# Two-layer encoder with adaptive modulation, dilated attention, pooling and gated FFN

A Trainium2 kernel in Tile, and a series of changes to it. Each change is traced through the code, then its result is given.

The kernel runs two encoder layers over 512 tokens of width 1024. `Net.chunks` lists the weight chunks in order of use; `chunk` loads each one over the SP queue into a `raw` tile, and `split` or `first_high` cuts it into a float32r high and low part, so that TensorE builds near-fp32 products from three matmuls in PSUM. Attention heads and modulation rows are generators that `slot` steps between projections, and `tail` interleaves residual matmuls with four layer-norm chains by a script string. Tiles share slots by tag, with six `raw`, eight `w` and 24 `g` slots and the PSUM banks `mm`, `s` and `pt`. Tile adds every semaphore, and the code under `tc.manual_schedule()` fixes the order of issue.

## The inputs

The reference program's inputs, by name, type and shape:

~~~text
x: float32 [1, 512, 1024]
c: float32 [1, 1024]
w_ada: float32 [2, 1024, 6144]
b_ada: float32 [2, 6144]
w_in: float32 [2, 1024, 7168]
w_pool_mix: float32 [2, 4, 128, 128]
pool_scale: float32 [2, 512]
w_att_out: float32 [2, 512, 1024]
w_pool_out: float32 [2, 512, 1024]
w_o: float32 [2, 1024, 1024]
ln1_g: float32 [2, 1024]
ln1_b: float32 [2, 1024]
w_ffn_in: float32 [2, 1024, 5632]
w_ffn_out: float32 [2, 2816, 1024]
ln2_g: float32 [2, 1024]
ln2_b: float32 [2, 1024]
~~~

## The kernel

This version passes the check below.

~~~python
import math
from contextlib import ExitStack
import numpy as np
import concourse.bacc as bacc
import concourse.bass as bass
import concourse.tile as tile
from concourse import mybir
from concourse._compat import with_exitstack
from concourse.bass_utils import run_bass_kernel_spmd
F32 = mybir.dt.float32
F32R = mybir.dt.float32r
AF = mybir.ActivationFunctionType
ALU = mybir.AluOpType
D = 1024
S = 512
L = 2
HD = 64
NH = 8
NG = 3
RATES = (1, 4, 16)
SPAN = 64
ATT = NH * HD
WINDOWS = (2, 4, 8, 16)
DFF = 2816
P = 128
KD = D // P
KF = DFF // P
NT = S // P
ALPHA = (2 * L) ** 0.25
EPS = 1e-5
NEG = -1e30
NRES = 5
TAIL_MIX = "g0x8 g1 c0 g1x2 c0x4 g1x5 g2 c1 g2 c1x2 c0 c1 g2 c0 c1 g2x5 c0x2 c1 c2 c1 g3 c0 g3 c1 c2 g3 c2 hx2 g3 h c2 c1 c2 g3 c1 g3x2 h g3 c3x3 h nx2 c2 c3 h c2 c3 c2x2 nx5 c2 nx2 c3 n c3x3 nx2 c3"
TAIL_FFN = "g0 h g1 g0x3 h g0 c0 g2 c0 h c0 g1 h g1x3 g2 c0 c1 g2 c1 g3x2 c1 g2 c0 g2 c1 h c0 h c2 g3 c0x2 h g3x2 c0x2 h c2x2 nx2 c1x2 c2x2 nx2 c2 c1x2 c3 c1 c3x2 c1 c3 n c3 c2x3 n c2 nx3 c3 n c3x4 nx6"
TAIL_END = "g0x5 c0x2 g1x5 c0x2 c1x2 g2x5 c1x2 c2x2 e3 c2x2 c3x4"
NBR = 3
POOL_V = "01111100"
POOL_F = "111111"
NW = 8
def slope(g, h):
    return 2.0 ** (-8.0 * (8 * g + h + 1) / 24.0)
class Net:
    def __init__(self, ctx, tc, a):
        self.tc = tc
        self.nc = tc.nc
        self.a = a
        pool = lambda name, bufs, **k: ctx.enter_context(tc.tile_pool(name=name, bufs=bufs, **k))
        self.cst = pool("cst", 1)
        self.sb = pool("sb", 1)
        self.ps = pool("ps", 1, space=bass.MemoryType.PSUM)
        self.dr = pool("dr", 1, space=bass.MemoryType.DRAM)
        self.n = 0
        self.plan = self.chunks()
        self.raws, self.ready = {}, {}
        self.pos = 0
        self.attn, self.ada, self.later = [], [], []
        self.gate = [[] for _ in range(2 * L)]
        self.scaled = set()
    def chunks(self):
        a, out = self.a, []
        res = lambda k: "w" if k < 4 else "g"
        for l in range(L):
            out += [(a["w_in"][l, k], res(k) if l == 0 else res(7 - k), -1 if POOL_V[k] == "1" else None) for k in range(KD)]
            out += [(a["w_in"][l, k], "w") for k in range(8, 12)]
            out += [(a["w_in"][l, k], "w") for k in range(36, 40)]
            out += [(a["w_in"][l, k], "w") for k in range(12, 36)]
            for m in range(8):
                if m % 2 == 0:
                    out.append((a["w_pool_out"][l, m // 2], "w"))
                out.append((a["w_in"][l, 48 + m], "w"))
            for m in range(8):
                if m % 2 == 0:
                    out.append((a["w_att_out"][l, m // 2], "w"))
                out.append((a["w_in"][l, 40 + m], "w"))
            out += [(a["w_o"][l, k], "w" if 3 <= k < 7 else "g", 2 * l) for k in range(KD)]
            out += [(a["w_ffn_in"][l, m], "w" if m < 4 or m >= 2 * NBR else "g", -1 if m < 2 * NBR and POOL_F[m] == "1" else None) for m in range(2 * KF)]
            out += [(a["w_ffn_out"][l, k], res(k - KF + NRES) if k >= KF - NRES else "w", 2 * l + 1) for k in range(KF)]
        return out
    def prefetch(self, loads, splits, scales=None):
        n = len(self.plan)
        scales = max(splits, scales or splits)
        loads = max(loads, scales)
        info = lambda i: (self.plan[i] + (None,))[2]
        for i in range(min(n, self.pos + loads)):
            if i not in self.raws and i not in self.ready:
                self.raws[i] = self.chunk(self.plan[i][0])
        for i in range(min(n, self.pos + scales)):
            if i in self.raws and i not in self.scaled and info(i) is not None and info(i) >= 0:
                assert not self.ada
                self.scaled.add(i)
                self.nc.gpsimd.tensor_mul(self.raws[i], self.raws[i], self.gate[info(i)][0])
        for i in range(min(n, self.pos + splits)):
            if i not in self.ready:
                raw = self.raws.pop(i)
                if self.plan[i][1] == "w":
                    hi, lo = (self.t("w", [P, D], F32R, NW) for _ in range(2))
                else:
                    hi, lo = self.g([P, D], F32R), self.g([P, D], F32R)
                self.split(hi, lo, raw, info(i) == -1)
                self.ready[i] = (hi, lo)
    def weights(self, loads=7, splits=3):
        self.prefetch(max(loads, 1), max(splits, 1), loads - 1)
        w = self.ready[self.pos]
        self.ready[self.pos] = True
        self.pos += 1
        return w
    def defer(self, n, fn):
        self.later.append([n, fn])
    def slot(self):
        due, keep = [], []
        for e in self.later:
            e[0] -= 1
            (due if e[0] <= 0 else keep).append(e)
        self.later = keep
        self.attn = [g for g in self.attn[::-1] if next(g, True) is None][::-1]
        for e in due:
            e[1]()
        while self.ada:
            if next(self.ada[0], True) is None:
                break
            self.ada.pop(0)
    def drain(self):
        while self.later or self.attn or self.ada:
            self.slot()
    def name(self, s):
        self.n += 1
        return f"{s}_{self.n}"
    def t(self, tag, shape, dt, bufs):
        return self.sb.tile(shape, dt, tag=tag, name=self.name(tag), bufs=bufs)
    def g(self, shape=(P, 2, S), dt=F32):
        return self.t("g", list(shape), dt, 24)
    def bank(self, tag="mm"):
        return self.ps.tile([P, S], F32, tag=tag, name=self.name(tag), bufs={"mm": 4, "s": 2, "pt": 2}[tag])
    def consts(self):
        nc, a = self.nc, self.a
        self.ident = self.cst.tile([P, P], F32, name="ident")
        self.eps = self.cst.tile([P, 1], F32, name="eps")
        self.silc = self.cst.tile([P, D], F32, name="silc")
        self.tab = self.cst.tile([P, 4, 256], F32, name="tab")
        self.qsc = self.cst.tile([P, 8], F32, name="qsc")
        self.edge = self.cst.tile([P, 4, 2, 8], F32, name="edge")
        self.bcol = self.cst.tile([P, L, 48], F32, name="bcol")
        self.pcol = self.cst.tile([P, L, 4], F32, name="pcol")
        self.mod = self.cst.tile([P, L, 48], F32, name="modc")
        one = self.cst.tile([P, P + 48], F32, name="one")[:, 0:P]
        row = self.g([1, D])
        nc.vector.memset(self.eps, EPS)
        nc.vector.memset(one, 1.0)
        nc.scalar.dma_start(out=row, in_=a["c"])
        nc.gpsimd.dma_start(out=self.ident, in_=a["k_ident"])
        nc.gpsimd.dma_start(out=self.bcol, in_=a["b_col"])
        b1 = self.bcol[:, :, 0:32].rearrange("p l (k e) -> p l k e", e=2)[:, :, :, 1]
        for b in (b1, self.bcol[:, :, 32:48]):
            nc.gpsimd.tensor_scalar(b, b, 1.0, None, op0=ALU.add)
        nc.scalar.activation(row, row, AF.Silu)
        nc.scalar.activation(self.t("nm", [P, 1], F32, 4), self.eps, AF.Sqrt)
        self.one = one
        self.sbank = [self.bank() for _ in range(2)]
        for hf in range(2):
            nc.tensor.matmul(self.sbank[hf], lhsT=one[0:1], rhs=row[:, hf * S : hf * S + S], start=True, stop=True)
    def warm(self, n):
        for _ in range(n):
            self.nc.tensor.matmul(self.bank()[:, 0:P], lhsT=self.one, rhs=self.one, start=True, stop=True)
    def more_consts(self):
        nc, a = self.nc, self.a
        nc.gpsimd.dma_start(out=self.qsc, in_=a["k_qsc"])
        nc.gpsimd.dma_start(out=self.tab, in_=a["k_tab"])
        nc.gpsimd.dma_start(out=self.edge, in_=a["k_edge"])
        nc.gpsimd.dma_start(out=self.pcol, in_=a["p_col"])
    def chunk(self, src):
        raw = self.t("raw", [P, D], F32, 6)
        self.nc.sync.dma_start(out=raw, in_=src)
        return raw
    def split(self, dst_hi, dst_lo, src, pool=False):
        self.nc.scalar.copy(dst_hi, src)
        (self.nc.gpsimd if pool else self.nc.vector).tensor_sub(dst_lo, src, dst_hi.bitcast(F32))
    def ada_load(self, l, m):
        return self.chunk(self.a["w_ada"][l, m])
    def ada_part(self, l, m, raw):
        self.nc.vector.scalar_tensor_tensor(raw, raw, 1.0, self.silc, op0=ALU.mult, op1=ALU.mult, accum_out=self.mod[:, l, m : m + 1])
    def ada_bias(self, l, m, n):
        c = slice(m, m + n)
        self.nc.vector.tensor_add(self.mod[:, l, c], self.mod[:, l, c], self.bcol[:, l, c])
    def ada_run(self, lc, mc, lg, mg, out):
        nc = self.nc
        cols = [(lc, mc + i) for i in range(16)] if lc < L else []
        jobs = cols + [(lg, mg + i) for i in range(KD)]
        raws = {}
        for i in range(len(jobs) + 1):
            if i < len(jobs):
                raws[i] = self.ada_load(*jobs[i])
            if i >= 1:
                self.ada_part(*jobs[i - 1], raws.pop(i - 1))
            if i and i == len(cols):
                self.ada_bias(lc, mc, 16)
            yield
        self.ada_bias(lg, mg, KD)
        yield
        yield
        pt = self.bank("pt")
        nc.tensor.transpose(pt[0:KD, 0:P], self.mod[:, lg, mg : mg + KD], self.ident)
        gr = self.t("gr", [KD, P], F32, 1)
        nc.vector.tensor_copy(gr, pt[0:KD, 0:P])
        d = self.dr.tile([1, D], F32, tag="dg", name=self.name("dg"), bufs=2)
        nc.gpsimd.dma_start(out=d.rearrange("o (k p) -> (o k) p", k=KD), in_=gr)
        row = self.g([P, D])
        nc.gpsimd.dma_start(out=row, in_=d.broadcast_to([P, D]))
        out.append(row)
    def mm3(self, out, whi, wlo, xhi, xlo, first, last):
        mm = self.nc.tensor.matmul
        mm(out, lhsT=whi, rhs=xhi, start=first, stop=False)
        mm(out, lhsT=whi, rhs=xlo, start=False, stop=False)
        mm(out, lhsT=wlo, rhs=xhi, start=False, stop=last)
    def proj(self, out, w, x, ks, woff=0, cols=slice(None), ends=None):
        hi, lo = w
        a, b = ends or (ks[0], ks[-1])
        for k in ks:
            o = woff + k * P
            xk = x(k)
            self.mm3(out[:, cols], hi[:, o : o + P], lo[:, o : o + P], xk[:, 0, cols], xk[:, 1, cols], k == a, k == b)
    def rstd(self, ss, n=1, scale=1.0 / D):
        nc = self.nc
        r = self.t("rs", [P, n], F32, 4)
        ve = self.t("ve", [P, n], F32, 4)
        tmp = self.t("nt", [P, n], F32, 4)
        nc.scalar.activation(r, ss, AF.Sqrt, bias=self.eps, scale=scale)
        nc.vector.tensor_scalar(ve, ss, -0.5 * scale, -0.5 * EPS, op0=ALU.mult, op1=ALU.add)
        nc.vector.reciprocal(r, r)
        if n == 1:
            nc.vector.tensor_scalar(tmp, r, ve, r, op0=ALU.mult, op1=ALU.mult)
            nc.vector.tensor_scalar(r, tmp, 1.5, r, op0=ALU.add, op1=ALU.mult)
        else:
            nc.vector.tensor_mul(tmp, r, ve)
            nc.vector.tensor_mul(tmp, tmp, r)
            nc.vector.scalar_tensor_tensor(r, tmp, 1.5, r, op0=ALU.add, op1=ALU.mult)
        return r
    def new_h(self):
        self.hA = [self.t("h", [P, 4, 2, S], F32R, 2) for _ in range(2)]
    def h(self, k):
        return self.hA[k // 4][:, k % 4]
    def h_turn(self, hn):
        nc = self.nc
        pbs = []
        for b in range(2):
            pb = self.bank("s")
            for i in range(4):
                k = 4 * b + i
                nc.tensor.transpose(pb[:, i * P : i * P + P], hn[:, k * P : k * P + P], self.ident)
            pbs.append(pb)
        return pbs
    def first_h(self):
        nc = self.nc
        xin = self.a["x"].rearrange("(r i) d -> r i d", r=NT)
        xs = [self.g([P, D]) for _ in range(NT)]
        for t in range(NT):
            nc.sync.dma_start(out=xs[t], in_=xin[t])
        hnT = [self.g([P, 2, S]) for _ in range(4)]
        hs = [self.g([P, D]) for _ in range(NT)]
        self.araw = {}
        self.first_ada(0, 0)
        self.prefetch(1, 0)
        self.first_ada(1, 0)
        mv = self.t("mv4", [P, 80 + 2 * NT], F32, 1)[:, 0 : 2 * NT].rearrange("p (t e) -> p t e", e=2)
        nm = self.t("nm4", [P, NT], F32, 1)
        rs = {}
        def stat(t):
            st = self.t("bst", [P, 2, 6], F32, 2)
            for i in range(2):
                nc.vector.bn_stats(out=st[:, i, :], in_=xs[t][:, i * S : i * S + S])
            nc.vector.bn_aggr(out=mv[:, t], in_=st)
        def stat_act(t):
            ns = self.t("nm", [P, 1], F32, 4)
            nc.scalar.activation(hs[t], xs[t], AF.Identity, scale=1.0 / D, accum_out=mv[:, t, 0:1])
            nc.scalar.activation(ns, mv[:, t, 0:1], AF.Copy, scale=-(D ** -0.5))
            nc.scalar.activation(hs[t], xs[t], AF.Square, bias=ns, scale=D ** -0.5, accum_out=mv[:, t, 1:2])
        def root(t):
            nc.vector.tensor_scalar(nm[:, t : t + 2], mv[:, t : t + 2, 0], -1.0, None, op0=ALU.mult)
            rs[t // 2] = self.rstd(mv[:, t : t + 2, 1], 2, 1.0)
        def norm(t, eng):
            r = rs[t // 2][:, t % 2 : t % 2 + 1]
            eng.tensor_scalar(hs[t], xs[t], nm[:, t : t + 1], r, op0=ALU.add, op1=ALU.mult)
        late = []
        def turn(t, rest=()):
            for b in range(2):
                pb = self.bank("pt" if b else "s")
                for i in range(4):
                    k = 4 * b + i
                    nc.tensor.transpose(pb[:, i * P : i * P + P], hs[t][:, k * P : k * P + P], self.ident)
                for i in range(2):
                    o = hnT[2 * b + i][:, :, t * P : t * P + P]
                    s = pb[:, i * 2 * P : (i + 1) * 2 * P].rearrange("p (a n) -> p a n", a=2)
                    if (b, i) in rest:
                        late.append((o, s))
                    else:
                        nc.scalar.copy(o, s)
        def silc(hf):
            nc.scalar.copy(self.silc[:, hf * S : hf * S + S], self.sbank[hf])
        stat(0)
        stat(1)
        root(0)
        norm(0, nc.gpsimd)
        norm(1, nc.gpsimd)
        stat_act(2)
        silc(0)
        stat(3)
        root(2)
        silc(1)
        norm(2, nc.vector)
        norm(3, nc.gpsimd)
        turn(0)
        turn(1)
        self.first_ada(0, 1)
        turn(2)
        turn(3, ((0, 1), (1, 0), (1, 1)))
        self.warm(9)
        return hnT, late
    def first_ada(self, k, stage):
        if stage == 0:
            self.araw[k] = [self.ada_load(0, 2 * k + c) for c in range(2)]
        else:
            for c in range(2):
                self.ada_part(0, 2 * k + c, self.araw[k][c])
            self.ada_bias(0, 2 * k, 2)
    def first_mod(self, hnT, k):
        src = hnT[k // 2][:, k % 2, :]
        sh, sc = (self.mod[:, 0, 2 * k + e : 2 * k + e + 1] for e in range(2))
        self.nc.scalar.activation(src, src, AF.Identity, bias=sh, scale=sc)
        self.nc.scalar.copy(self.h(k)[:, 0, :], src)
    def first_low(self, hnT, k):
        hh, src = self.h(k), hnT[k // 2][:, k % 2, :]
        self.nc.vector.tensor_sub(hh[:, 1, :], src, hh[:, 0, :].bitcast(F32))
    def first_high(self, k):
        raw = self.raws.pop(k)
        if self.plan[k][1] == "w":
            hi, lo = (self.t("w", [P, D], F32R, NW) for _ in range(2))
        else:
            hi, lo = self.g([P, D], F32R), self.g([P, D], F32R)
        self.nc.scalar.copy(hi, raw)
        self.ready[k] = (hi, lo)
        return lambda: self.nc.vector.tensor_sub(lo, raw, hi.bitcast(F32))
    def values(self, l, hnT, late=()):
        nc = self.nc
        self.vb = [self.g([P, 2, S]) for _ in range(NT)]
        w, pv = {}, {}
        def part(k, p, g, steps=(0, 1, 2)):
            hh, tk, c = self.h(k), slice(p * P, p * P + P), slice(g * S, g * S + S)
            for i in steps:
                hi, wi = ((0, 0), (1, 0), (0, 1))[i]
                nc.tensor.matmul(pv[p, g], lhsT=hh[:, hi, tk], rhs=w[k][wi][:, c], start=k == 0 and i == 0, stop=k == KD - 1 and i == 2)
        def done(p, g):
            if (p + g) % 2:
                nc.vector.tensor_copy(self.vb[p][:, g, :], pv[p, g])
            else:
                nc.scalar.copy(self.vb[p][:, g, :], pv[p, g])
        if hnT is not None:
            first = [(p, g) for g in range(2) for p in range(NT)][:7]
            for (p, g), tag in zip(first, ["mm"] * 4 + ["s"] * 2 + ["pt"]):
                pv[p, g] = self.bank(tag)
            self.raws[1] = self.chunk(self.plan[1][0])
            low = self.first_high(0)
            self.first_mod(hnT, 0)
            for o, i in late:
                nc.vector.tensor_copy(o, i)
            self.first_low(hnT, 0)
            low()
            for k in range(KD):
                if k + 1 < KD:
                    if k + 2 < KD:
                        self.first_ada(k + 2, 0)
                        self.raws[k + 2] = self.chunk(self.plan[k + 2][0])
                    low = self.first_high(k + 1)
                    self.first_ada(k + 1, 1)
                    self.first_mod(hnT, k + 1)
                    low()
                    self.first_low(hnT, k + 1)
                w[k] = self.ready[k]
                self.ready[k] = True
                self.pos += 1
                for i in range(3):
                    for p, g in first:
                        part(k, p, g, (i,))
            for p, g in first:
                done(p, g)
            rest = [(3, 1)]
        else:
            rest = [(p, g) for p in range(NT) for g in range(2)]
        for p, g in rest:
            pv[p, g] = self.bank("pt" if p in (0, 3) else "mm")
            for k in range(KD):
                if k not in w:
                    w[k] = self.weights(4, 1)
                part(k, p, g)
                if hnT is None and k % 4 == 3:
                    yield
            if (p, g) == (3, 1):
                self.prefetch(4, 2)
            done(p, g)
        self.vs = [self.g([P, 2, S]) for _ in range(3)]
        def shifted(j, vp):
            for b, tag in enumerate(("s", "pt")):
                sh = range(4) if b == 0 else range(4, 5)
                pt = self.bank(tag)
                for i, s in enumerate(sh):
                    nc.tensor.transpose(pt[:, i * P : i * P + P], vp[:, s].rearrange("d u c -> d (u c)"), self.ident)
                for i, s in enumerate(sh):
                    o = self.vs[s // 2][:, s % 2, j * P : j * P + P]
                    if i % 2:
                        nc.scalar.copy(o, pt[:, i * P : i * P + P])
                    else:
                        nc.vector.tensor_copy(o, pt[:, i * P : i * P + P])
        for j in range(4):
            self.slot()
            pb = self.bank()
            self.proj(pb, self.weights(), self.h, range(KD))
            self.defer(2, lambda j=j, vp=self.padded(pb): shifted(j, vp))
    def padded(self, pb):
        nc = self.nc
        vp = self.t("kp", [P, 5, 8, 16], F32, 5)
        src = pb.rearrange("d (c u t) -> d t u c", c=16, u=8)
        nc.gpsimd.memset(vp[:, 0, 0:4], 0.0)
        nc.gpsimd.memset(vp[:, 4, 4:8], 0.0)
        nc.scalar.copy(vp[:, 0:4, 4:8], src[:, :, 0:4])
        nc.vector.tensor_copy(vp[:, 1:5, 0:4], src[:, :, 4:8])
        return vp
    def stacked(self, full, his, los):
        nc = self.nc
        sides = (slice(0, 64), slice(64, 128))
        for h, hs in enumerate(sides):
            nc.scalar.copy(his[h][hs], full[hs])
        for h, hs in enumerate(sides):
            nc.vector.tensor_sub(los[h], full[hs], his[h][hs].bitcast(F32))
    def key_tiles(self, pb):
        full = self.padded(pb)
        ks = [self.t("kp", [P, 5, 8, 16], F32R, 5) for _ in range(4)]
        self.stacked(full, ks, (ks[2][0:64], ks[3][64:128]))
        for k in (ks[0], ks[2]):
            self.nc.gpsimd.tensor_copy(k[64:128], k[0:64].bitcast(F32))
        for k in (ks[1], ks[3]):
            self.nc.gpsimd.tensor_copy(k[0:64], k[64:128].bitcast(F32))
        return ks
    def query_tiles(self, pb, j):
        full = self.t("q0", [P, S], F32, 2)
        o = full.rearrange("d (t c) -> d t c", t=4)
        self.nc.scalar.activation(o, pb.rearrange("d (c t) -> d t c", t=4), AF.Copy, scale=self.qsc[:, j : j + 1])
        q = self.g([P, 2, S], F32R)
        self.stacked(full, (q[:, 0], q[:, 1]), (q[64:128, 0], q[0:64, 1]))
        return q
    def pair_queries(self, pb, sc):
        q = self.g([P, 2, S], F32R)
        self.nc.scalar.activation(q[:, 0], pb, AF.Copy, scale=sc)
        self.nc.vector.scalar_tensor_tensor(q[:, 1], pb, sc, q[:, 0].bitcast(F32), op0=ALU.mult, op1=ALU.subtract)
        return q
    def pair_keys(self, pb):
        nc = self.nc
        ks = [self.g([P, NT, 2, P], F32R) for _ in range(2)]
        src = pb.rearrange("d (t k) -> d t k", t=NT)
        sides = (slice(0, 64), slice(64, 128))
        for k in ks:
            for h, hs in enumerate(sides):
                nc.gpsimd.memset(k[hs, :, 1 - h].bitcast(F32), 0.0)
        for h, hs in enumerate(sides):
            nc.scalar.copy(ks[0][hs, :, h], src[hs])
        for h, hs in enumerate(sides):
            nc.vector.tensor_sub(ks[1][hs, :, h], src[hs], ks[0][hs, :, h].bitcast(F32))
        return ks
    def qk(self, l, j):
        out = {}
        def evict(nm, pb):
            if nm == "k0":
                out[nm] = self.key_tiles(pb)
            elif nm == "q0":
                out[nm] = self.query_tiles(pb, j)
            elif nm[0] == "q":
                out[nm] = self.pair_queries(pb, self.qsc[:, 4 + j : 5 + j])
            else:
                out[nm] = self.pair_keys(pb)
        for nm in ("q0", "k0", "q1", "k1", "q2", "k2"):
            self.slot()
            pb = self.bank()
            self.proj(pb, self.weights(), self.h, range(KD))
            self.defer(1, lambda nm=nm, pb=pb: evict(nm, pb))
        return out
    def attention(self, j, x, res):
        nc = self.nc
        st = self.t("st", [P, 2, 4, 2, 2], F32, 2)
        sta = self.t("sta", [P, 4, 2, 2], F32, 2)
        pr, ptr, pvs = {}, {}, {}
        def scores(blk):
            s, tt = divmod(blk, 2)
            pr[blk] = self.g([P, 2, 2, 256])
            sc = [self.bank("s") for _ in range(2)]
            for ti in range(2):
                t = 2 * tt + ti
                tk = slice(t * P, t * P + P)
                mm = nc.tensor.matmul
                for h in range(2):
                    if s == 0:
                        o = sc[h][:, ti * 256 : ti * 256 + 256]
                        q, ks = x["q0"][:, h, tk], x["k0"]
                        k = lambda z: z[:, t : t + 2].rearrange("d b u c -> d (b u c)")
                        mm(o, lhsT=q, rhs=k(ks[h]), start=True, stop=False)
                        mm(o, lhsT=q, rhs=k(ks[2 + h]), start=False, stop=True)
                    else:
                        o = sc[ti][:, h * 256 : h * 256 + 256]
                        q, ks = x[f"q{h + 1}"], x[f"k{h + 1}"]
                        k = lambda z: z[:, t].rearrange("d h k -> d (h k)")
                        self.mm3(o, q[:, 0, tk], q[:, 1, tk], k(ks[0]), k(ks[1]), True, True)
            for ti in range(2):
                t = 2 * tt + ti
                for h in range(2):
                    o = pr[blk][:, h, ti]
                    if s == 0:
                        tb, acc = (0 if t == 0 else 2 if t == 3 else 1), sta[:, t, h]
                        i0, i1, o2 = sc[h][:, ti * 256 : ti * 256 + 256], self.tab[:, tb], o
                    else:
                        acc = st[:, 1, t, h]
                        i0 = sc[ti].rearrange("q (g h k) -> q h g k", g=2, h=2)[:, h]
                        i1, o2 = (z.rearrange("q (g k) -> q g k", g=2) for z in (self.tab[:, 3], o))
                    nc.vector.tensor_tensor_reduce(
                        out=o2, in0=i0, in1=i1, op0=ALU.add, op1=ALU.min,
                        scale=-slope(s, 2 * j + h), scalar=3e38, accum_out=acc[:, 0:1],
                    )
                    nc.scalar.activation(o, o, AF.Exp, bias=acc[:, 0:1], scale=-1.0, accum_out=acc[:, 1:2])
        def transposes(blk):
            ptr[blk] = self.g([P, 2, S])
            if blk < 2:
                for h in range(2):
                    pt = self.bank("pt")
                    for ti in range(2):
                        for b in range(2):
                            c = (2 * ti + b) * P
                            nc.tensor.transpose(pt[:, c : c + P], pr[blk][:, h, ti, b * P : b * P + P], self.ident)
                    if h:
                        nc.vector.tensor_copy(ptr[blk][:, h], pt)
                    else:
                        nc.scalar.copy(ptr[blk][:, h], pt)
            else:
                pt = self.bank("pt")
                for h in range(2):
                    for ti in range(2):
                        c = (2 * h + ti) * P
                        nc.tensor.transpose(pt[:, c : c + P], pr[blk][:, h, ti, 0:P], self.ident)
                o = ptr[blk].rearrange("k h (t b q) -> k (h t) b q", t=2, b=2)
                i = pr[blk].rearrange("q h t (b k) -> q (h t) b k", b=2)
                nc.vector.transpose(o[:, :, 1], i[:, :, 1])
                nc.scalar.copy(o[:, :, 0], pt.rearrange("k (a q) -> k a q", a=4))
        def values(blk):
            s, tt = divmod(blk, 2)
            if tt == 0:
                pvs[s] = self.bank()
            pv = pvs[s]
            for ti in range(2):
                t = 2 * tt + ti
                for b in range(2):
                    for h in range(2):
                        hd = (2 * j + h) * HD
                        c = (2 * ti + b) * P
                        rhs = ptr[blk][:, h, c : c + P]
                        if s == 0:
                            o = pv[64 * h : 64 * h + 64].rearrange("d (c t) -> d t c", t=4)[:, t]
                            v = self.vs[(t + b) // 2][:, (t + b) % 2, hd : hd + HD]
                        else:
                            o = pv[64 * h : 64 * h + 64, t * P : t * P + P]
                            v = self.vb[t][:, b, hd : hd + HD]
                        nc.tensor.matmul(o, lhsT=v, rhs=rhs, start=b == 0, stop=b == 1)
        def exchange():
            d1 = self.dr.tile([P, 16], F32, tag="d1", name=self.name("d1"), bufs=2)
            nc.gpsimd.dma_start(out=d1, in_=sta.rearrange("q t h e -> q (t h e)"))
            nc.gpsimd.dma_start(out=st[:, 0].rearrange("q p h e -> q p (h e)"), in_=d1.rearrange("(p c) (t e) -> (c t) p e", p=4, t=4))
        wt = self.t("wt", [P, 2, 2, 4], F32, 2)
        def weigh():
            nmn = self.t("nmn", [P, 4, 2], F32, 2)
            es = self.t("es", [P, 2, 2, 4], F32, 2)
            z = self.t("z1", [P, 2, 4], F32, 2)
            nc.vector.tensor_tensor(nmn, st[:, 0, :, :, 0], st[:, 1, :, :, 0], op=ALU.min)
            for s in range(2):
                nc.vector.tensor_sub(wt[:, s], nmn.rearrange("q p h -> q h p"), st[:, s, :, :, 0].rearrange("q p h -> q h p"))
            nc.scalar.activation(wt, wt, AF.Exp)
            for s in range(2):
                nc.vector.tensor_mul(es[:, s], wt[:, s], st[:, s, :, :, 1].rearrange("q p h -> q h p"))
            nc.vector.tensor_add(z, es[:, 0], es[:, 1])
            nc.vector.reciprocal(z, z)
            for s in range(2):
                nc.vector.tensor_mul(wt[:, s], wt[:, s], z)
        def spread():
            pt = self.bank("pt")
            nc.tensor.transpose(pt[0:16, 0:P], wt.rearrange("q s h p -> q (s h p)"), self.ident)
            wr = self.t("wr", [16, P], F32, 2)
            nc.vector.tensor_copy(wr, pt[0:16, 0:P])
            d2 = self.dr.tile([2, 2, S], F32, tag="d2", name=self.name("d2"), bufs=2)
            nc.gpsimd.dma_start(out=d2.rearrange("s h (p i) -> (s h p) i", p=4), in_=wr)
            wb = self.g([P, 2, S])
            for h in range(2):
                nc.gpsimd.dma_start(out=wb[64 * h : 64 * h + 64], in_=d2[:, h][None].broadcast_to([64, 2, S]))
            return wb
        def combine(wb):
            for s in range(2):
                nc.vector.tensor_mul(wb[:, s], pvs[s], wb[:, s])
            nc.vector.tensor_add(wb[:, 0], wb[:, 0], wb[:, 1])
            at = self.g([P, 2, S], F32R)
            self.split(at[:, 0], at[:, 1], wb[:, 0])
            res.append(at)
        for i in range(4):
            if i >= 1:
                transposes(i - 1)
            scores(i)
            if i == 2:
                exchange()
            if i == 3:
                values(0)
                values(1)
            yield
        transposes(3)
        weigh()
        yield
        values(2)
        values(3)
        wb = spread()
        yield
        yield
        combine(wb)
    def pooling(self, l, res):
        nc = self.nc
        mix = self.t("q0", [P, 4, P], F32, 2)
        nc.gpsimd.dma_start(out=mix, in_=self.a["w_mix"][l])
        mw = self.g([P, 2, 4, P], F32R)
        self.split(mw[:, 0], mw[:, 1], mix)
        def mixed(g, pp):
            pm = self.bank()
            self.mm3(pm, mw[:, 0, g], mw[:, 1, g], pp[:, 0], pp[:, 1], True, True)
            po = self.g([P, 2, S], F32R)
            sc = self.pcol[:, l, g : g + 1]
            nc.scalar.activation(po[:, 0], pm, AF.Copy, scale=sc)
            nc.vector.scalar_tensor_tensor(po[:, 1], pm, sc, po[:, 0].bitcast(F32), op0=ALU.mult, op1=ALU.subtract)
            res.append(po)
        for g, win in enumerate(WINDOWS):
            self.slot()
            pb = self.bank()
            self.proj(pb, self.weights(), self.h, range(KD))
            E = S + 16
            u = self.g([P, D])
            nc.gpsimd.memset(u[:, 0:8], 0.0)
            nc.gpsimd.memset(u[:, 8 + S : E], 0.0)
            nat = lambda z, p: z.rearrange("c (t u s p) -> c p s t u", t=4, u=8, s=4)[:, p]
            cls = lambda z, p: z.rearrange("c (p s u t) -> c p s t u", p=4, s=4, u=8)[:, p]
            for p in range(4):
                nc.scalar.copy(nat(u[:, 8 : 8 + S], p), cls(pb, p))
            cur = self.g([P, D])
            nc.vector.tensor_add(cur[:, 1:E], u[:, 0 : E - 1], u[:, 1:E])
            lo, hi, sft = 1, E, 1
            for i in range(g):
                nb = self.g([P, D])
                lo, hi = lo + sft, hi - sft
                nc.vector.tensor_add(nb[:, lo:hi], cur[:, lo - sft : hi - sft], cur[:, lo + sft : hi + sft])
                cur = nb
                sft *= 2
            for i in range(2):
                o = cur[:, 8:16] if i == 0 else cur[:, S : S + 8]
                nc.vector.tensor_mul(o, o, self.edge[:, g, i])
            v = u[:, 8 : 8 + S]
            nc.vector.scalar_tensor_tensor(v, cur[:, 8 : 8 + S], 1.0 / win, v, op0=ALU.mult, op1=ALU.subtract)
            pp = self.g([P, 2, S], F32R)
            def parts(cur=cur, v=v, pp=pp, nat=nat, cls=cls):
                for p in range(4):
                    nc.scalar.copy(cls(cur[:, 0:S], p), nat(v, p))
                self.split(pp[:, 0], pp[:, 1], cur[:, 0:S])
            self.defer(1, parts)
            self.defer(3, lambda g=g, pp=pp: mixed(g, pp))
    def gates(self, l, pooled):
        nc = self.nc
        ty = []
        for m in range(8):
            self.slot()
            if m % 2 == 0:
                wp = self.weights()
                tm = self.g([P, 2, S])
                ty += [tm[:, 0], tm[:, 1]]
            pg = self.bank()
            self.proj(pg, self.weights(), self.h, range(KD))
            nc.scalar.activation(ty[m], pg, AF.Sigmoid)
            py = self.bank()
            self.proj(py, wp, lambda k: pooled[k], range(4), woff=(m % 2) * S)
            nc.vector.tensor_mul(ty[m], ty[m], py)
        return ty
    def merge(self, l, att, ty):
        nc = self.nc
        out = []
        for m in range(8):
            self.slot()
            if m % 2 == 0:
                wa = self.weights()
                sg = self.g([P, 2, S])
            pg = self.bank()
            self.proj(pg, self.weights(), self.h, range(KD))
            s = sg[:, m % 2]
            nc.scalar.activation(s, pg, AF.Sigmoid)
            if m == 7:
                self.prefetch(7, 5)
            py = self.bank()
            self.proj(py, wa, lambda k: att[k], range(4), woff=(m % 2) * S)
            nc.vector.tensor_mul(s, s, py)
            nc.vector.tensor_add(s, s, ty[m])
            if m == 7:
                self.prefetch(7, 7)
            mg = self.g([P, 2, S], F32R)
            self.split(mg[:, 0], mg[:, 1], s)
            out.append(mg)
        self.drain()
        return out
    def tail(self, src, nres, rows, xsrc, xdst, nxt, script, calls):
        nc = self.nc
        K = len(src)
        tags = ("s", "s", "pt", "pt", "mm", "mm", "mm", "mm")
        acc = [[self.bank(tags[2 * t + hf]) for hf in range(2)] for t in range(NT)]
        def gemm(t, k, w, hfs=(0, 1)):
            hi, lo = w
            tk = slice(t * P, t * P + P)
            mm = nc.tensor.matmul
            for part, ws in ((0, (hi, lo)), (1, (hi,))):
                for wi, wx in enumerate(ws):
                    for hf in hfs:
                        mm(acc[t][hf], lhsT=src[k][:, part, tk], rhs=wx[:, hf * S : hf * S + S],
                               start=k == 0 and part == 0 and wi == 0, stop=k == K - 1 and part == 1)
        for k in range(K - nres):
            w = self.weights()
            for t in range(NT):
                gemm(t, k, w)
        g, b = rows()
        res = {k: self.weights(4, 1) for k in range(K - nres, K)}
        nc.scalar.activation(self.t("nm", [P, 1], F32, 4), self.eps, AF.Sqrt)
        chains, at = {}, [K - nres] * NT
        for tok in script.split():
            tok, n = (tok.split("x") + ["1"])[:2]
            for i in range(int(n)):
                if tok[0] in calls:
                    calls[tok[0]]()
                elif tok[0] == "c":
                    next(chains[int(tok[1])], None)
                else:
                    t = int(tok[1])
                    if t not in chains:
                        x = self.g([P, D])
                        nc.gpsimd.dma_start(out=x, in_=xsrc(t))
                        chains[t] = self.chain(t, acc[t], x, g, b, xdst(t), nxt)
                    if tok[0] == "e":
                        for hf in range(2):
                            for k in range(K - nres, K):
                                gemm(t, k, res[k], (hf,))
                    else:
                        gemm(t, at[t], res[at[t]])
                        at[t] += 1
    def chain(self, t, acc, x, g, b, dst, nxt):
        nc = self.nc
        z, hn = self.g([P, D]), self.g([P, D])
        sm = self.t("sm", [P, 2], F32, 4)
        half = [slice(hf * S, hf * S + S) for hf in range(2)]
        for hf, c in enumerate(half):
            nc.vector.scalar_tensor_tensor(z[:, c], x[:, c], ALPHA, acc[hf], op0=ALU.mult, op1=ALU.add, accum_out=sm[:, hf : hf + 1])
        nm = self.t("nm", [P, 1], F32, 4)
        ss = self.t("ss", [P, 1], F32, 4)
        nc.vector.tensor_scalar(nm, sm[:, 0:1], sm[:, 1:2], -1.0 / D, op0=ALU.add, op1=ALU.mult)
        nc.scalar.activation(hn, z, AF.Square, bias=nm, scale=1.0, accum_out=ss)
        yield
        nc.vector.scalar_tensor_tensor(x, z, nm, g, op0=ALU.add, op1=ALU.mult)
        yield
        r = self.rstd(ss)
        yield
        if nxt is None:
            for c in half:
                nc.vector.scalar_tensor_tensor(z[:, c], x[:, c], r, b[:, c], op0=ALU.mult, op1=ALU.add)
                nc.sync.dma_start(out=dst[:, c], in_=z[:, c])
            return
        sm2 = self.t("sm", [P, 2], F32, 4)
        nc.vector.scalar_tensor_tensor(z, x, r, b, op0=ALU.mult, op1=ALU.add, accum_out=sm2[:, 0:1])
        nc.gpsimd.dma_start(out=dst, in_=z)
        nm = self.t("nm", [P, 1], F32, 4)
        ss = self.t("ss", [P, 1], F32, 4)
        nc.vector.tensor_scalar(nm, sm2[:, 0:1], -1.0 / D, None, op0=ALU.mult)
        nc.scalar.activation(hn, z, AF.Square, bias=nm, scale=1.0, accum_out=ss)
        yield
        r = self.rstd(ss)
        nc.vector.tensor_scalar(nm, nm, r, None, op0=ALU.mult)
        nc.scalar.activation(hn, z, AF.Identity, bias=nm, scale=r)
        yield
        pbs = self.h_turn(hn)
        yield
        tmp = [self.t("q0", [P, 4, P], F32, 2) for _ in range(2)]
        l, which = nxt
        for q in range(2):
            for i in range(4):
                m = 16 * which + 8 * q + 2 * i
                sh, sc = self.mod[:, l, m : m + 1], self.mod[:, l, m + 1 : m + 2]
                nc.vector.tensor_scalar(tmp[q][:, i, :], pbs[q][:, i * P : i * P + P], sc, sh, op0=ALU.mult, op1=ALU.add)
            nc.scalar.copy(self.hA[q][:, :, 0, t * P : t * P + P], tmp[q])
            yield
        for q in range(2):
            hh = self.hA[q][:, :, :, t * P : t * P + P]
            nc.vector.tensor_sub(hh[:, :, 1], tmp[q], hh[:, :, 0].bitcast(F32))
            yield
    def rows(self, l, i):
        nc = self.nc
        g = self.g([P, D])
        b = self.g([P, D])
        nc.gpsimd.dma_start(out=g, in_=self.a[f"ln{i}_g"][l : l + 1, :].broadcast_to([P, D]))
        nc.gpsimd.dma_start(out=b, in_=self.a[f"ln{i}_b"][l : l + 1, :].broadcast_to([P, D]))
        return g, b
    def ffn_in(self, l, br):
        nc = self.nc
        gt = [None] * KF
        def fin(m, pa, pb):
            tmp = self.g([P, 2, S])
            nc.scalar.activation(tmp[:, 0], pa, AF.Silu)
            nc.vector.tensor_mul(tmp[:, 1], tmp[:, 0], pb)
            gt[m] = self.g([P, 2, S], F32R)
            self.split(gt[m][:, 0], gt[m][:, 1], tmp[:, 1])
        for i in range(2 * NBR):
            self.proj(br[i][1], br[i][0], self.h, range(KD), cols=slice(256, 512))
            if i % 2:
                self.prefetch(4, (i + 1) // 2)
                fin(i // 2, br[i - 1][1], br[i][1])
        for m in range(NBR, KF):
            pq = []
            for i in range(2):
                self.slot()
                pb = self.bank()
                self.proj(pb, self.weights(), self.h, range(KD))
                pq.append(pb)
            fin(m, *pq)
        return gt
    def run(self):
        a = self.a
        self.consts()
        xs = [self.dr.tile([NT, P, D], F32, name=f"xs{i}") for i in range(3)]
        xin = a["x"].rearrange("(r i) d -> r i d", r=NT)
        xout = a["out"].rearrange("(r i) d -> r i d", r=NT)
        xsrc = [lambda t: xin[t]] + [lambda t, s=s: s[t] for s in xs]
        xdst = [lambda t, s=s: s[t] for s in xs] + [lambda t: xout[t]]
        hnT, late = self.first_h()
        self.new_h()
        for l in range(L):
            if l == 0:
                for _ in self.values(0, hnT, late):
                    pass
                self.more_consts()
            else:
                for _ in vals:
                    pass
            pooled, att = [], []
            self.pooling(l, pooled)
            self.ada.append(self.ada_run(l, 16, l, 32, self.gate[2 * l]))
            for j in range(4):
                x = self.qk(l, j)
                self.attn.append(self.attention(j, x, att))
            ty = self.gates(l, pooled)
            merged = self.merge(l, att, ty)
            self.new_h()
            br = []
            def bridge():
                for i in range(2 * NBR):
                    pb = self.bank("mm" if i >= 2 else "pt")
                    for ks in (range(4), range(4, 8)):
                        self.proj(pb, br[i][0], self.h, ks, cols=slice(0, 256), ends=(0, 7))
                        if ks[-1] == 7:
                            br[i] = (br[i][0], pb)
                        yield
            pre = bridge()
            calls = {"h": lambda: br.append((self.weights(4, 1), None)), "n": lambda: next(pre)}
            self.tail(merged, KD, lambda: self.rows(l, 1), xsrc[2 * l], xdst[2 * l], (l, 1), TAIL_MIX, calls)
            self.ada.append(self.ada_run(l + 1, 0, l, 40, self.gate[2 * l + 1]))
            gt = self.ffn_in(l, br)
            self.drain()
            if l + 1 < L:
                self.new_h()
            ahead = iter(range(1, 20))
            more = l + 1 < L
            vals = self.values(l + 1, None) if more else None
            calls = {"h": lambda: self.prefetch(4, min(8, next(ahead))), "n": lambda: next(vals)}
            self.tail(gt, NRES, lambda: self.rows(l, 2), xsrc[2 * l + 1], xdst[2 * l + 1],
                      (l + 1, 0) if more else None, TAIL_FFN if more else TAIL_END, calls)
@with_exitstack
def encoder(ctx: ExitStack, tc: tile.TileContext, a):
    with tc.manual_schedule():
        Net(ctx, tc, a).run()
def constants():
    ident = np.eye(P, dtype=np.float32)
    tab = np.zeros((4, P, 256), np.float32)
    row, col = np.arange(P)[:, None], np.arange(256)[None, :]
    for v, t in enumerate((0, 1, 3)):
        qt = 128 * t + 16 * (row % 8) + 4 * (row // 8 % 4) + row // 32
        kt = 128 * t - 64 + 16 * (col // 16) + 4 * (col % 4) + col // 4 % 4
        d = np.abs(kt - qt)
        ok = (d <= SPAN) & (kt >= 0) & (kt < S)
        tab[v] = np.where(ok, -d, NEG)
    step = lambda z: 32 * (z % 4) + 4 * (z // 4 % 8) + z // 32 % 4
    d = np.abs(step(col) - step(row))
    r21 = slope(2, 0) / slope(1, 0)
    tab[3] = np.where(col < 128, np.where(d <= SPAN, -4.0 * d, NEG), np.where(d % 4 == 0, -4.0 * r21 * d, NEG))
    qsc = np.zeros((P, 8), np.float32)
    for s in range(2):
        for j in range(4):
            for h in range(2):
                qsc[64 * h : 64 * h + 64, 4 * s + j] = HD**-0.5 / slope(s, 2 * j + h)
    edge = np.ones((4, 2, 8), np.float32)
    t = np.arange(S)
    for g, w in enumerate(WINDOWS):
        cnt = np.clip(t + w // 2, 0, S) - np.clip(t - w // 2, 0, S)
        edge[g, 0], edge[g, 1] = w / cnt[:8], w / cnt[-8:]
    c = np.ascontiguousarray
    return {
        "k_ident": ident,
        "k_tab": c(tab.transpose(1, 0, 2)),
        "k_qsc": qsc,
        "k_edge": c(np.broadcast_to(edge, (P, 4, 2, 8))),
    }
def layout(i):
    c = np.ascontiguousarray
    i = {k: np.asarray(v) for k, v in i.items()}
    w_in = i["w_in"]
    tile_m = lambda w: w.reshape(L, KD, P, -1, P).transpose(0, 3, 2, 1, 4).reshape(L, -1, P, D)
    qkv = w_in[:, :, : 9 * ATT].reshape(L, D, NG, 3, 4, P)
    v12 = qkv[:, :, 1:, 2].reshape(L, KD, P, 2 * ATT)
    v0 = tile_m(c(qkv[:, :, 0, 2]).reshape(L, D, ATT))
    qk = tile_m(c(qkv[:, :, :, :2].transpose(0, 1, 4, 2, 3, 5)).reshape(L, D, 24 * P))
    rest = tile_m(w_in[:, :, 9 * ATT :])
    out_w = lambda w: w.reshape(L, 4, P, 4, 2, P).transpose(0, 3, 2, 4, 1, 5).reshape(L, 4, P, D)
    f = i["w_ffn_in"].reshape(L, D, 2, KF, P).transpose(0, 1, 3, 2, 4).reshape(L, D, 2 * DFF)
    ada = i["w_ada"].reshape(L, D, 6, KD, P).transpose(0, 2, 3, 4, 1)
    cols = ada[:, [0, 1, 3, 4]].reshape(L, 2, 2, KD, P, D).transpose(0, 1, 3, 2, 4, 5)
    ada = np.concatenate([cols.reshape(L, 32, P, D), ada[:, [2, 5]].reshape(L, 16, P, D)], axis=1)
    b_ada = i["b_ada"].reshape(L, 6, KD, P)
    b_col = b_ada[:, [0, 1, 3, 4]].reshape(L, 2, 2, KD, P).transpose(0, 1, 3, 2, 4).reshape(L, 32, P)
    b_col = np.concatenate([b_col, b_ada[:, [2, 5]].reshape(L, 16, P)], axis=1).transpose(2, 0, 1)
    return {
        "x": c(i["x"].reshape(4, 8, 4, 4, D).transpose(3, 2, 1, 0, 4).reshape(S, D)),
        "c": c(i["c"].reshape(1, D)),
        "w_ada": c(ada),
        "b_col": c(b_col),
        "w_in": c(np.concatenate([v12, v0, qk, rest], axis=1)),
        "w_mix": c(i["w_pool_mix"].transpose(0, 2, 1, 3)),
        "p_col": c(i["pool_scale"].reshape(L, 4, P).transpose(2, 0, 1)),
        "w_att_out": c(out_w(i["w_att_out"])),
        "w_pool_out": c(out_w(i["w_pool_out"])),
        "w_o": c(i["w_o"].reshape(L, KD, P, D)),
        "ln1_g": c(i["ln1_g"]),
        "ln1_b": c(i["ln1_b"]),
        "w_ffn_in": c(tile_m(f)),
        "w_ffn_out": c(i["w_ffn_out"].reshape(L, KF, P, D)),
        "ln2_g": c(i["ln2_g"]),
        "ln2_b": c(i["ln2_b"]),
        **constants(),
    }
def kernel(**inputs):
    arrays = layout(inputs)
    nc = bacc.Bacc("TRN2", target_bir_lowering=False, num_devices=1, dynamic_dma_scratch_size=8192)
    a = {}
    for n, v in arrays.items():
        a[n] = nc.dram_tensor(n, v.shape, mybir.dt.from_np(v.dtype), kind="ExternalInput").ap()
    a["out"] = nc.dram_tensor("out", (S, D), F32, kind="ExternalOutput").ap()
    with tile.TileContext(nc) as tc:
        encoder(tc, a)
    r = run_bass_kernel_spmd(nc, [arrays], core_ids=[0])
    return np.ascontiguousarray(r.results[0]["out"].reshape(4, 4, 8, 4, D).transpose(3, 2, 1, 0, 4)).reshape(1, S, D)
~~~

## The check

Each version is built for the chip and then run in the instruction-level simulator with its race detector on. The run must end, and the outputs must be finite and agree with the reference within bounds. A version can fail by a data race (a PSUM bank conflict among them), a semaphore race, a deadlock, NaN or inf, wrong values, a read of memory that it has not written, or a refusal by the build. The simulator fills memory that was never written with NaN and refuses most reads of bytes that still belong to an earlier tile. Tile gives a tile its slot at its first write; tiles of one tag take their slots in the order in which the code first writes them, while other ready work may be reordered; a deadlock over slots is found when the kernel is built.

## Change 1, to the kernel above

~~~diff
--- before.py
+++ after.py
@@ -34,9 +34,8 @@
 TAIL_FFN = "g0 h g1 g0x3 h g0 c0 g2 c0 h c0 g1 h g1x3 g2 c0 c1 g2 c1 g3x2 c1 g2 c0 g2 c1 h c0 h c2 g3 c0x2 h g3x2 c0x2 h c2x2 nx2 c1x2 c2x2 nx2 c2 c1x2 c3 c1 c3x2 c1 c3 n c3 c2x3 n c2 nx3 c3 n c3x4 nx6"
 TAIL_END = "g0x5 c0x2 g1x5 c0x2 c1x2 g2x5 c1x2 c2x2 e3 c2x2 c3x4"
 NBR = 3
+NW = 8
 POOL_V = "01111100"
-POOL_F = "111111"
-NW = 8
 def slope(g, h):
     return 2.0 ** (-8.0 * (8 * g + h + 1) / 24.0)
 class Net:
@@ -73,7 +72,7 @@
                     out.append((a["w_att_out"][l, m // 2], "w"))
                 out.append((a["w_in"][l, 40 + m], "w"))
             out += [(a["w_o"][l, k], "w" if 3 <= k < 7 else "g", 2 * l) for k in range(KD)]
-            out += [(a["w_ffn_in"][l, m], "w" if m < 4 or m >= 2 * NBR else "g", -1 if m < 2 * NBR and POOL_F[m] == "1" else None) for m in range(2 * KF)]
+            out += [(a["w_ffn_in"][l, m], "w" if m < 4 or m >= 2 * NBR else "g", -1 if m < 2 * NBR else None) for m in range(2 * KF)]
             out += [(a["w_ffn_out"][l, k], res(k - KF + NRES) if k >= KF - NRES else "w", 2 * l + 1) for k in range(KF)]
         return out
     def prefetch(self, loads, splits, scales=None):
@@ -142,7 +141,7 @@
         self.bcol = self.cst.tile([P, L, 48], F32, name="bcol")
         self.pcol = self.cst.tile([P, L, 4], F32, name="pcol")
         self.mod = self.cst.tile([P, L, 48], F32, name="modc")
-        one = self.cst.tile([P, P + 48], F32, name="one")[:, 0:P]
+        one = self.cst.tile([P, P], F32, name="one")
         row = self.g([1, D])
         nc.vector.memset(self.eps, EPS)
         nc.vector.memset(one, 1.0)
@@ -227,12 +226,11 @@
         nc.vector.tensor_scalar(ve, ss, -0.5 * scale, -0.5 * EPS, op0=ALU.mult, op1=ALU.add)
         nc.vector.reciprocal(r, r)
         if n == 1:
-            nc.vector.tensor_scalar(tmp, r, ve, r, op0=ALU.mult, op1=ALU.mult)
-            nc.vector.tensor_scalar(r, tmp, 1.5, r, op0=ALU.add, op1=ALU.mult)
+            nc.vector.scalar_tensor_tensor(tmp, r, ve, r, op0=ALU.mult, op1=ALU.mult)
         else:
             nc.vector.tensor_mul(tmp, r, ve)
             nc.vector.tensor_mul(tmp, tmp, r)
-            nc.vector.scalar_tensor_tensor(r, tmp, 1.5, r, op0=ALU.add, op1=ALU.mult)
+        nc.vector.scalar_tensor_tensor(r, tmp, 1.5, r, op0=ALU.add, op1=ALU.mult)
         return r
     def new_h(self):
         self.hA = [self.t("h", [P, 4, 2, S], F32R, 2) for _ in range(2)]
@@ -766,9 +764,10 @@
         r = self.rstd(ss)
         yield
         if nxt is None:
-            for c in half:
+            for o, n, eng in ((0, S, nc.sync), (S, S // 2, nc.scalar), (S + S // 2, S // 2, nc.sync)):
+                c = slice(o, o + n)
                 nc.vector.scalar_tensor_tensor(z[:, c], x[:, c], r, b[:, c], op0=ALU.mult, op1=ALU.add)
-                nc.sync.dma_start(out=dst[:, c], in_=z[:, c])
+                eng.dma_start(out=dst[:, c], in_=z[:, c])
             return
         sm2 = self.t("sm", [P, 2], F32, 4)
         nc.vector.scalar_tensor_tensor(z, x, r, b, op0=ALU.mult, op1=ALU.add, accum_out=sm2[:, 0:1])
~~~

The change drops `POOL_F`, shrinks `one` to `[P, P]`, computes the single-column step of `rstd` with `scalar_tensor_tensor`, and stores the final output in three pieces over two DMA queues. Two things are to be checked: whether the three slices of `z` and `dst` cover every column once, each stored after its write, and whether `rstd` with `n == 1` still yields `(r * ve * r + 1.5) * r`.

With `nxt is None` the loop takes `(0, S)`, `(S, S // 2)` and `(S + S // 2, S // 2)`: columns 0 to 511, 512 to 767 and 768 to 1023 of 1024. In each trip `scalar_tensor_tensor` writes `z[:, c]`, and `eng.dma_start` reads the same slice into `dst[:, c]`. Tile records this read after write and makes the DMA wait for VectorE. The `AF.Square` activation that read the old `z` produced `ss`, from which `r` comes, so it is over before the overwrite. The two queues need no order between them, because no two pieces share a column.

For `n == 1` the first call forms `(r * ve) * r` in `tmp`, with `ve` as the per-partition scalar. The dedented last line forms `(tmp + 1.5) * r` for either `n`. All operands start at partition 0.

`one` is still read over 128 columns only. `POOL_F` held `"1"` at all six indices below `2 * NBR`, so the plan is the same list.

Verdict: it passes the check.

Result: the version passed the check.

## Change 2, on top of change 1

~~~diff
--- before.py
+++ after.py
@@ -141,7 +141,7 @@
         self.bcol = self.cst.tile([P, L, 48], F32, name="bcol")
         self.pcol = self.cst.tile([P, L, 4], F32, name="pcol")
         self.mod = self.cst.tile([P, L, 48], F32, name="modc")
-        one = self.cst.tile([P, P], F32, name="one")
+        one = self.cst.tile([P, P + 48], F32, name="one")[:, 0:P]
         row = self.g([1, D])
         nc.vector.memset(self.eps, EPS)
         nc.vector.memset(one, 1.0)
@@ -226,11 +226,12 @@
         nc.vector.tensor_scalar(ve, ss, -0.5 * scale, -0.5 * EPS, op0=ALU.mult, op1=ALU.add)
         nc.vector.reciprocal(r, r)
         if n == 1:
-            nc.vector.scalar_tensor_tensor(tmp, r, ve, r, op0=ALU.mult, op1=ALU.mult)
+            nc.vector.tensor_scalar(tmp, r, ve, r, op0=ALU.mult, op1=ALU.mult)
+            nc.vector.tensor_scalar(r, tmp, 1.5, r, op0=ALU.add, op1=ALU.mult)
         else:
             nc.vector.tensor_mul(tmp, r, ve)
             nc.vector.tensor_mul(tmp, tmp, r)
-        nc.vector.scalar_tensor_tensor(r, tmp, 1.5, r, op0=ALU.add, op1=ALU.mult)
+            nc.vector.scalar_tensor_tensor(r, tmp, 1.5, r, op0=ALU.add, op1=ALU.mult)
         return r
     def new_h(self):
         self.hA = [self.t("h", [P, 4, 2, S], F32R, 2) for _ in range(2)]
@@ -725,7 +726,6 @@
                 gemm(t, k, w)
         g, b = rows()
         res = {k: self.weights(4, 1) for k in range(K - nres, K)}
-        nc.scalar.activation(self.t("nm", [P, 1], F32, 4), self.eps, AF.Sqrt)
         chains, at = {}, [K - nres] * NT
         for tok in script.split():
             tok, n = (tok.split("x") + ["1"])[:2]
~~~

The change pads the allocation of `one` again, returns the single-column `rstd` to two `tensor_scalar` calls, and removes the dummy `AF.Sqrt` activation from `tail`. Two things are to be checked: whether the four `nm` slots still serve the interleaved chains without a write waiting on a later read, and whether `tensor_scalar` may write `r` while reading `r` as its second scalar.

A chain's first `nm` is last read by `scalar_tensor_tensor(x, z, nm, g, ...)`, one yield after its write. The second is written two yields after that read and is last read by the `AF.Identity` activation. A chain thus never has two `nm` tiles with reads still to be issued, and a new first write finds at most three such tiles, one for each other chain. Four slots are enough. The removed activation wrote an `nm` that nothing read. The Trainium skill's page "ScalarE: Activation LUTs" states that the back end puts a table load before every activation that needs one, so `rstd` still gets its table.

`tensor_scalar(tmp, r, ve, r, ...)` has two float32 pointer scalars, hence one dtype. In `tensor_scalar(r, tmp, 1.5, r, ...)` each partition has one element, and `(tmp + 1.5) * r` cannot exist before `r` is read, so writing `r` in place loses nothing. Tile makes each call wait for the write of its scalar. The padded `one` is filled and read only over `[:, 0:P]`.

Verdict: it passes the check.

Result: the version passed the check.

## Change 3, on top of change 2

~~~diff
--- before.py
+++ after.py
@@ -600,19 +600,18 @@
             self.split(at[:, 0], at[:, 1], wb[:, 0])
             res.append(at)
         for i in range(4):
+            scores(i)
             if i >= 1:
                 transposes(i - 1)
-            scores(i)
             if i == 2:
                 exchange()
-            if i == 3:
-                values(0)
-                values(1)
+            if i >= 2:
+                values(i - 2)
             yield
         transposes(3)
+        values(2)
         weigh()
         yield
-        values(2)
         values(3)
         wb = spread()
         yield
@@ -694,13 +693,11 @@
             s = sg[:, m % 2]
             nc.scalar.activation(s, pg, AF.Sigmoid)
             if m == 7:
-                self.prefetch(7, 5)
+                self.prefetch(7, 6)
             py = self.bank()
             self.proj(py, wa, lambda k: att[k], range(4), woff=(m % 2) * S)
             nc.vector.tensor_mul(s, s, py)
             nc.vector.tensor_add(s, s, ty[m])
-            if m == 7:
-                self.prefetch(7, 7)
             mg = self.g([P, 2, S], F32R)
             self.split(mg[:, 0], mg[:, 1], s)
             out.append(mg)
@@ -726,6 +723,7 @@
                 gemm(t, k, w)
         g, b = rows()
         res = {k: self.weights(4, 1) for k in range(K - nres, K)}
+        nc.scalar.activation(self.t("nm", [P, 1], F32, 4), self.eps, AF.Sqrt)
         chains, at = {}, [K - nres] * NT
         for tok in script.split():
             tok, n = (tok.split("x") + ["1"])[:2]
~~~

The change issues `scores` before `transposes`, moves `values` earlier in `attention`, merges two `prefetch` calls in `merge` into one, and adds a dummy `AF.Sqrt` to `tail`. Two things are to be checked: whether the `g` slots and `mm` banks suffice in the new order without a wait on later work, and whether the eight `w` slots hold `wa` beside the chunks split by `prefetch(7, 6)`.

In `gates` at `m == 2` the last attention issues `scores(2)`. The `g` tiles then held are four `vb`, three `vs`, four `pooled`, three `att`, six of `q1`, `k1`, `q2`, `k2`, one `tm`, `ptr[0]` and `pr[1]`: 23 of 24, so `pr[2]` takes the last. `transposes(1)` ends the TensorE reads of `pr[1]`, which makes room for `ptr[1]`. `values(0)` then frees `ptr[0]` and `vs[0]` ahead of the `pg` matmuls whose Sigmoid first writes the next `tm`. One step later the matmuls of `scores(3)` free the six query and key tiles before `ptr[2]` needs a slot.

`pvs[0]` and `pvs[1]` live until `combine`. Beside them stand `pg` and `py`, or one pending and one new projection: four `mm` banks.

At `m == 7` the gate's `w` pair is freed by `proj(pg, ...)`, which precedes the prefetch. `prefetch(7, 6)` covers `w_o` chunks 0 to 5, of which 3, 4 and 5 are `"w"`: six slots, and two for `wa` make eight. The dummy `nm` has no reader.

Verdict: it passes the check.

Result: the version passed the check.

## Change 4, on top of change 1

~~~diff
--- before.py
+++ after.py
@@ -319,23 +319,15 @@
             for c in range(2):
                 self.ada_part(0, 2 * k + c, self.araw[k][c])
             self.ada_bias(0, 2 * k, 2)
-    def first_mod(self, hnT, k):
+    def first_h_tile(self, hnT, k, late=()):
+        nc = self.nc
+        hh = self.h(k)
         src = hnT[k // 2][:, k % 2, :]
-        sh, sc = (self.mod[:, 0, 2 * k + e : 2 * k + e + 1] for e in range(2))
-        self.nc.scalar.activation(src, src, AF.Identity, bias=sh, scale=sc)
-        self.nc.scalar.copy(self.h(k)[:, 0, :], src)
-    def first_low(self, hnT, k):
-        hh, src = self.h(k), hnT[k // 2][:, k % 2, :]
-        self.nc.vector.tensor_sub(hh[:, 1, :], src, hh[:, 0, :].bitcast(F32))
-    def first_high(self, k):
-        raw = self.raws.pop(k)
-        if self.plan[k][1] == "w":
-            hi, lo = (self.t("w", [P, D], F32R, NW) for _ in range(2))
-        else:
-            hi, lo = self.g([P, D], F32R), self.g([P, D], F32R)
-        self.nc.scalar.copy(hi, raw)
-        self.ready[k] = (hi, lo)
-        return lambda: self.nc.vector.tensor_sub(lo, raw, hi.bitcast(F32))
+        nc.vector.tensor_scalar(src, src, self.mod[:, 0, 2 * k + 1 : 2 * k + 2], self.mod[:, 0, 2 * k : 2 * k + 1], op0=ALU.mult, op1=ALU.add)
+        nc.scalar.copy(hh[:, 0, :], src)
+        for o, i in late:
+            nc.vector.tensor_copy(o, i)
+        nc.vector.tensor_sub(hh[:, 1, :], src, hh[:, 0, :].bitcast(F32))
     def values(self, l, hnT, late=()):
         nc = self.nc
         self.vb = [self.g([P, 2, S]) for _ in range(NT)]
@@ -354,29 +346,19 @@
             first = [(p, g) for g in range(2) for p in range(NT)][:7]
             for (p, g), tag in zip(first, ["mm"] * 4 + ["s"] * 2 + ["pt"]):
                 pv[p, g] = self.bank(tag)
-            self.raws[1] = self.chunk(self.plan[1][0])
-            low = self.first_high(0)
-            self.first_mod(hnT, 0)
-            for o, i in late:
-                nc.vector.tensor_copy(o, i)
-            self.first_low(hnT, 0)
-            low()
+            self.first_h_tile(hnT, 0, late)
+            self.first_ada(1, 1)
             for k in range(KD):
-                if k + 1 < KD:
-                    if k + 2 < KD:
-                        self.first_ada(k + 2, 0)
-                        self.raws[k + 2] = self.chunk(self.plan[k + 2][0])
-                    low = self.first_high(k + 1)
-                    self.first_ada(k + 1, 1)
-                    self.first_mod(hnT, k + 1)
-                    low()
-                    self.first_low(hnT, k + 1)
-                w[k] = self.ready[k]
-                self.ready[k] = True
-                self.pos += 1
+                w[k] = self.weights(2, 2 if k + 1 < KD else 1)
+                if k + 2 < KD:
+                    self.first_ada(k + 2, 0)
                 for i in range(3):
                     for p, g in first:
                         part(k, p, g, (i,))
+                    if i == 0 and k + 1 < KD:
+                        self.first_h_tile(hnT, k + 1)
+                if k + 2 < KD:
+                    self.first_ada(k + 2, 1)
             for p, g in first:
                 done(p, g)
             rest = [(3, 1)]
@@ -599,19 +581,18 @@
             self.split(at[:, 0], at[:, 1], wb[:, 0])
             res.append(at)
         for i in range(4):
+            scores(i)
             if i >= 1:
                 transposes(i - 1)
-            scores(i)
             if i == 2:
                 exchange()
-            if i == 3:
-                values(0)
-                values(1)
+            if i >= 2:
+                values(i - 2)
             yield
         transposes(3)
+        values(2)
         weigh()
         yield
-        values(2)
         values(3)
         wb = spread()
         yield
@@ -693,13 +674,11 @@
             s = sg[:, m % 2]
             nc.scalar.activation(s, pg, AF.Sigmoid)
             if m == 7:
-                self.prefetch(7, 5)
+                self.prefetch(7, 6)
             py = self.bank()
             self.proj(py, wa, lambda k: att[k], range(4), woff=(m % 2) * S)
             nc.vector.tensor_mul(s, s, py)
             nc.vector.tensor_add(s, s, ty[m])
-            if m == 7:
-                self.prefetch(7, 7)
             mg = self.g([P, 2, S], F32R)
             self.split(mg[:, 0], mg[:, 1], s)
             out.append(mg)
@@ -764,10 +743,9 @@
         r = self.rstd(ss)
         yield
         if nxt is None:
-            for o, n, eng in ((0, S, nc.sync), (S, S // 2, nc.scalar), (S + S // 2, S // 2, nc.sync)):
-                c = slice(o, o + n)
+            for c in half:
                 nc.vector.scalar_tensor_tensor(z[:, c], x[:, c], r, b[:, c], op0=ALU.mult, op1=ALU.add)
-                eng.dma_start(out=dst[:, c], in_=z[:, c])
+                nc.sync.dma_start(out=dst[:, c], in_=z[:, c])
             return
         sm2 = self.t("sm", [P, 2], F32, 4)
         nc.vector.scalar_tensor_tensor(z, x, r, b, op0=ALU.mult, op1=ALU.add, accum_out=sm2[:, 0:1])
@@ -778,7 +756,7 @@
         nc.scalar.activation(hn, z, AF.Square, bias=nm, scale=1.0, accum_out=ss)
         yield
         r = self.rstd(ss)
-        nc.vector.tensor_scalar(nm, nm, r, None, op0=ALU.mult)
+        nc.vector.tensor_mul(nm, nm, r)
         nc.scalar.activation(hn, z, AF.Identity, bias=nm, scale=r)
         yield
         pbs = self.h_turn(hn)
@@ -950,7 +928,7 @@
     }
 def kernel(**inputs):
     arrays = layout(inputs)
-    nc = bacc.Bacc("TRN2", target_bir_lowering=False, num_devices=1, dynamic_dma_scratch_size=8192)
+    nc = bacc.Bacc("TRN2", target_bir_lowering=False, num_devices=1)
     a = {}
     for n, v in arrays.items():
         a[n] = nc.dram_tensor(n, v.shape, mybir.dt.from_np(v.dtype), kind="ExternalInput").ap()
~~~

The change rebuilds the first layer's value loop around `first_h_tile`, reorders `attention`, merges prefetches in `merge`, restores two-piece output stores, and leaves `dynamic_dma_scratch_size` at its default. Two things are to be checked: whether all SBUF pools fit beside the default DMA scratch, and whether each `first_h_tile` follows the writes of its `self.mod` columns and of its whole `hnT` slice.

`bacc.Bacc("TRN2", target_bir_lowering=False, num_devices=1)` names no scratch size. The Trainium skill's page "SBUF — State Buffer" gives 224 KiB per partition less 16 KiB of DMA-descriptor scratch, which is 212992 bytes. The `cst` tiles take 4096 each for `silc` and `tab`, 512 each for `ident` and `one`, 384 each for `bcol` and `modc`, 256 for `edge` and 68 for the rest: 10308. At most 202684 remain. In `sb`, 24 `g` tiles need 98304, eight `w` 32768, two `h` 32768, six `raw` 24576, five `kp` 12800 and two `q0` 4096. These six tags alone make 205312, so pool `sb` does not fit.

`first_ada(0, 1)` runs in `first_h` and `first_ada(1, 1)` before the loop. `first_ada(k + 2, 1)` closes trip `k`, one trip ahead of the tile that reads its columns. The `late` copies fill `hnT[1]` to `hnT[3]`, while the first tile reads `hnT[0]`. This order is right, but the build stops at the allocation of `sb`.

Verdict: the build refuses it.

Result: the version was refused by the build.

~~~text
ValueError: Not enough space for pool "sb" with 204 kb per partition, max_allocated=0 in MemoryType.SB. There was 197.75 kb per partition left
  Pool allocated at kernel.py:46
  line 937, in kernel: encoder(tc, a)
~~~

## Change 5, on top of change 2

~~~diff
--- before.py
+++ after.py
@@ -59,7 +59,7 @@
         a, out = self.a, []
         res = lambda k: "w" if k < 4 else "g"
         for l in range(L):
-            out += [(a["w_in"][l, k], res(k) if l == 0 else res(7 - k), -1 if POOL_V[k] == "1" else None) for k in range(KD)]
+            out += [(a["w_in"][l, k], res(k) if l == 0 else res(7 - k), -1) for k in range(KD)]
             out += [(a["w_in"][l, k], "w") for k in range(8, 12)]
             out += [(a["w_in"][l, k], "w") for k in range(36, 40)]
             out += [(a["w_in"][l, k], "w") for k in range(12, 36)]
@@ -111,9 +111,9 @@
             e[0] -= 1
             (due if e[0] <= 0 else keep).append(e)
         self.later = keep
-        self.attn = [g for g in self.attn[::-1] if next(g, True) is None][::-1]
         for e in due:
             e[1]()
+        self.attn = [g for g in self.attn if next(g, True) is None]
         while self.ada:
             if next(self.ada[0], True) is None:
                 break
@@ -127,7 +127,7 @@
     def t(self, tag, shape, dt, bufs):
         return self.sb.tile(shape, dt, tag=tag, name=self.name(tag), bufs=bufs)
     def g(self, shape=(P, 2, S), dt=F32):
-        return self.t("g", list(shape), dt, 24)
+        return self.t("g", list(shape), dt, 23)
     def bank(self, tag="mm"):
         return self.ps.tile([P, S], F32, tag=tag, name=self.name(tag), bufs={"mm": 4, "s": 2, "pt": 2}[tag])
     def consts(self):
@@ -726,6 +726,7 @@
                 gemm(t, k, w)
         g, b = rows()
         res = {k: self.weights(4, 1) for k in range(K - nres, K)}
+        nc.scalar.activation(self.t("nm", [P, 1], F32, 4), self.eps, AF.Sqrt)
         chains, at = {}, [K - nres] * NT
         for tok in script.split():
             tok, n = (tok.split("x") + ["1"])[:2]
~~~

The change sends the subtraction for each of a layer's first eight weight chunks in `prefetch` to GpSimd, runs due entries before attention steps in `slot`, steps the oldest generator first, cuts `g` to 23 slots, and adds a dummy `AF.Sqrt`. Two things are to be checked: whether 23 `g` slots suffice with no first write waiting on a later release, and whether `kp` tiles and PSUM banks are released in time under the new `slot` order.

At `m == 2` of `gates` the last attention is at `i == 2`. After `transposes(1)` the `g` slots hold four `vb`, three `vs`, four `pooled`, three `att`, six tiles of `q1`, `k1`, `q2`, `k2`, the `tm` of `m == 0`, `ptr[0]` and `ptr[1]`: 23, which is all of them. `scores(2)` now needs `pr[2]`, first written by `tensor_tensor_reduce` on VectorE.

Every holder waits for later code. `vs` and both `ptr` end in `values(0)` and `values(1)`, which stand on TensorE behind `transposes(2)`, a reader of `pr[2]`. Queries and keys end in `scores(3)`, `vb` in `values(2)` and `values(3)`, `pooled` at `m == 7`, and `att` and `tm` in `merge`. The write waits for a slot that only work behind it frees. `tc.manual_schedule()` fixes VectorE's order of issue, so the following `tensor_sub` calls of `split` stall, the six `raw` slots stay full, and the next `chunk` load waits too.

`scores(1)` releases the `kp` tiles one `slot` before the next `key_tiles`, and due entries that run first free `mm` banks earlier. The circle over `g` remains.

Verdict: it deadlocks.

Result: the version deadlocked.

~~~text
DeadlockException: Deadlock detected!
Tile raw_518_2938 (needed by I-2939, InstDMACopy from kernel.py::171) is waiting for a slot of tag 'raw' of pool 'sb' (bufs=6); all of that tag's slots are held by raw_459_2588, raw_470_2651, raw_475_2659, raw_487_2744, raw_498_2828, raw_503_2836.
Tile g_494_2802 (needed by I-2817, InstCustomDveAnt from kernel.py::518) is waiting for a slot of tag 'g' of pool 'sb' (bufs=23); all of that tag's slots are held by g_108_588, g_109_589, g_110_590, g_168_950, g_180_1013, g_187_1059, g_196_1107, g_319_1797, g_398_2246, g_427_2405, g_439_2490, g_440_2491, g_451_2555, g_462_2618, g_463_2619, g_473_2657, g_479_2707, g_480_2710, g_491_2789, g_53_242, g_54_243, g_55_244, g_56_245.
If the tiles on a line above must be live at the same time, raise bufs= for their tag or give some of them another tag.
[cut]
~~~
